# A change to a kernel

A Trainium2 kernel in Tile for eight cores. Each change is traced through the code before it is run; then its result is given, and at the end why.

## The reference

~~~python
import math
import jax
import jax.numpy as jnp
from jax import lax
import numpy as np
D_MODEL = 2048
BATCH = 1
SEQ = 256
DEPTH = 2
N_MIXERS = 2
N_ATTN_LAYERS = (DEPTH + 1) // 2
N_CONV_LAYERS = DEPTH // 2
HEAD_DIM = 128
N_HEADS = D_MODEL // HEAD_DIM
N_KV_HEADS = 4
N_REP = N_HEADS // N_KV_HEADS
IDX_HEADS = 16
IDX_DIM = 64
TOPK_MAX = 256
Q_BLOCK = 128
CONV_WIDTH = 3
FFN_HIDDEN = int(math.ceil(8 * D_MODEL / 3 / 256) * 256)
ROPE_THETA = 10000.0
RMS_EPS = 1e-6
Q_COLS = N_HEADS * HEAD_DIM
KV_COLS = N_KV_HEADS * HEAD_DIM
QI_COLS = IDX_HEADS * IDX_DIM
ATTN_IN_COLS = Q_COLS + 2 * KV_COLS + QI_COLS + IDX_DIM + IDX_HEADS
ATTN_SPLITS = (Q_COLS, Q_COLS + KV_COLS, Q_COLS + 2 * KV_COLS,
               Q_COLS + 2 * KV_COLS + QI_COLS, Q_COLS + 2 * KV_COLS + QI_COLS + IDX_DIM)
kernel_name = "hybrid_dsa_shortconv_swiglu"
def _rmsnorm(x, g):
    xf = x.astype(jnp.float32)
    y = xf * lax.rsqrt(jnp.mean(xf * xf, axis=-1, keepdims=True) + RMS_EPS)
    return (y * g.astype(jnp.float32)).astype(x.dtype)
def _rope_tables(seq_len, dim):
    inv_freq = 1.0 / (ROPE_THETA ** (jnp.arange(0, dim, 2, dtype=jnp.float32) / dim))
    ang = jnp.arange(seq_len, dtype=jnp.float32)[:, None] * inv_freq[None, :]
    return jnp.cos(ang)[None, :, None, :], jnp.sin(ang)[None, :, None, :]
def _rope(x, cos, sin):
    xf = x.astype(jnp.float32)
    x1, x2 = jnp.split(xf, 2, axis=-1)
    out = jnp.concatenate([x1 * cos - x2 * sin, x2 * cos + x1 * sin], axis=-1)
    return out.astype(x.dtype)
def _dsa_mixer(h, w_in, q_norm, k_norm, w_out):
    B, S, _ = h.shape
    proj = h @ w_in
    q, k, v, qi, ki, wi = jnp.split(proj, ATTN_SPLITS, axis=-1)
    q = q.reshape(B, S, N_HEADS, HEAD_DIM)
    k = k.reshape(B, S, N_KV_HEADS, HEAD_DIM)
    v = v.reshape(B, S, N_KV_HEADS, HEAD_DIM)
    qi = qi.reshape(B, S, IDX_HEADS, IDX_DIM)
    ki = ki.reshape(B, S, 1, IDX_DIM)
    cos_h, sin_h = _rope_tables(S, HEAD_DIM)
    cos_i, sin_i = _rope_tables(S, IDX_DIM)
    q = _rope(_rmsnorm(q, q_norm), cos_h, sin_h)
    k = _rope(_rmsnorm(k, k_norm), cos_h, sin_h)
    qi = _rope(qi, cos_i, sin_i)
    ki = _rope(ki, cos_i, sin_i)[:, :, 0, :]
    wi = wi * (IDX_HEADS ** -0.5 * IDX_DIM ** -0.5)
    topk = min(TOPK_MAX, S // 4)
    key_pos = jnp.arange(S)
    batch_idx = jnp.arange(B)[:, None, None]
    scale = HEAD_DIM ** -0.5
    def block(qb):
        start = qb * Q_BLOCK
        tq = start + jnp.arange(Q_BLOCK)
        qi_b = lax.dynamic_slice_in_dim(qi, start, Q_BLOCK, axis=1)
        wi_b = lax.dynamic_slice_in_dim(wi, start, Q_BLOCK, axis=1)
        q_b = lax.dynamic_slice_in_dim(q, start, Q_BLOCK, axis=1)
        rel = jax.nn.relu(jnp.einsum('bqhd,bsd->bqhs', qi_b, ki).astype(jnp.float32))
        idx_score = jnp.einsum('bqhs,bqh->bqs', rel, wi_b.astype(jnp.float32))
        causal = key_pos[None, None, :] <= tq[None, :, None]
        idx_score = jnp.where(causal, idx_score, -jnp.inf)
        _, sel = lax.top_k(idx_score, topk)
        k_sel = k[batch_idx, sel]
        v_sel = v[batch_idx, sel]
        q_g = q_b.reshape(B, Q_BLOCK, N_KV_HEADS, N_REP, HEAD_DIM)
        logits = jnp.einsum('bqgrd,bqkgd->bqgrk', q_g, k_sel).astype(jnp.float32) * scale
        valid = (sel <= tq[None, :, None])[:, :, None, None, :]
        p = jax.nn.softmax(jnp.where(valid, logits, -jnp.inf), axis=-1).astype(v.dtype)
        o = jnp.einsum('bqgrk,bqkgd->bqgrd', p, v_sel)
        return o.reshape(B, Q_BLOCK, N_HEADS * HEAD_DIM)
    o = lax.map(block, jnp.arange(S // Q_BLOCK))
    o = jnp.transpose(o, (1, 0, 2, 3)).reshape(B, S, N_HEADS * HEAD_DIM)
    return o @ w_out
def _shortconv_mixer(h, w_in, conv_w, w_out):
    proj = h @ w_in
    b_gate, c_gate, u = jnp.split(proj, 3, axis=-1)
    z = c_gate * u
    zp = jnp.pad(z, ((0, 0), (CONV_WIDTH - 1, 0), (0, 0)))
    y = conv_w[0] * zp[:, :-2] + conv_w[1] * zp[:, 1:-1] + conv_w[2] * zp[:, 2:]
    return (b_gate * y) @ w_out
def _swiglu(h, w_gate, w_up, w_down):
    return (jax.nn.silu(h @ w_gate) * (h @ w_up)) @ w_down
def setup_float32(seed: int = 0) -> dict:
    key = jax.random.key(0)
    ks = jax.random.split(key, 16)
    f32 = jnp.float32
    def w(k, shape, fan_in):
        return jax.random.normal(k, shape, f32) * (fan_in ** -0.5)
    def gain(k, shape):
        return 1.0 + 0.02 * jax.random.normal(k, shape, f32)
    na, nc = N_ATTN_LAYERS, N_CONV_LAYERS
    return {
        "x": jax.random.normal(ks[0], (BATCH, SEQ, D_MODEL), f32),
        "attn_norm": gain(ks[1], (na, D_MODEL)),
        "attn_w_in": w(ks[2], (na, D_MODEL, ATTN_IN_COLS), D_MODEL),
        "attn_q_norm": gain(ks[3], (na, HEAD_DIM)),
        "attn_k_norm": gain(ks[4], (na, HEAD_DIM)),
        "attn_w_out": w(ks[5], (na, N_HEADS * HEAD_DIM, D_MODEL), N_HEADS * HEAD_DIM),
        "conv_norm": gain(ks[6], (nc, D_MODEL)),
        "conv_w_in": w(ks[7], (nc, D_MODEL, 3 * D_MODEL), D_MODEL),
        "conv_w": w(ks[8], (nc, CONV_WIDTH, D_MODEL), CONV_WIDTH),
        "conv_w_out": w(ks[9], (nc, D_MODEL, D_MODEL), D_MODEL),
        "ffn_norm": gain(ks[10], (DEPTH, D_MODEL)),
        "ffn_w_gate": w(ks[11], (DEPTH, D_MODEL, FFN_HIDDEN), D_MODEL),
        "ffn_w_up": w(ks[12], (DEPTH, D_MODEL, FFN_HIDDEN), D_MODEL),
        "ffn_w_down": w(ks[13], (DEPTH, FFN_HIDDEN, D_MODEL), FFN_HIDDEN),
    }
def reference_float32(x, attn_norm, attn_w_in, attn_q_norm, attn_k_norm, attn_w_out,
              conv_norm, conv_w_in, conv_w, conv_w_out,
              ffn_norm, ffn_w_gate, ffn_w_up, ffn_w_down):
    for i in range(DEPTH):
        j = i // N_MIXERS
        if i % N_MIXERS == 0:
            x = x + _dsa_mixer(_rmsnorm(x, attn_norm[j]), attn_w_in[j], attn_q_norm[j],
                               attn_k_norm[j], attn_w_out[j])
        else:
            x = x + _shortconv_mixer(_rmsnorm(x, conv_norm[j]), conv_w_in[j], conv_w[j], conv_w_out[j])
        x = x + _swiglu(_rmsnorm(x, ffn_norm[i]), ffn_w_gate[i], ffn_w_up[i], ffn_w_down[i])
    return x
_drawn_inputs = setup_float32
def setup_float32(seed=0):
    import zlib
    import numpy as np
    out = dict(_drawn_inputs(seed))
    spreads = {}
    factors = {'attn_q_norm': 8.0, 'attn_k_norm': 8.0, 'conv_norm': 2.828, 'ffn_norm': 3.277}
    for name, (base, spread) in spreads.items():
        noise = np.random.default_rng([zlib.crc32(name.encode()), seed]).standard_normal(out[name].shape)
        drawn = base * np.exp(spread * noise) if base else spread * noise
        out[name] = jnp.asarray(drawn.astype(out[name].dtype))
    for name, factor in factors.items():
        out[name] = (out[name] * factor).astype(out[name].dtype)
    return out
def setup_inputs():
    return {k: jnp.asarray(v).astype(jnp.bfloat16) for k, v in setup_float32(0).items()}
def reference(**inputs):
    out = reference_float32(**{k: v.astype(jnp.float32) for k, v in inputs.items()})
    return jax.tree.map(lambda v: v.astype(jnp.bfloat16), out)
~~~

## The kernel

This version passes the check below.

~~~python
import numpy as np
import concourse.bass as bass
from concourse import mybir
BF = mybir.dt.bfloat16
F32 = mybir.dt.float32
ACT = mybir.ActivationFunctionType
OP = mybir.AluOpType
AX = mybir.AxisListType
G8 = [list(range(8))]
ALL = ("core_a", "core_b", "hbm")
NEG = -1.0e30
EPS = 1e-6
def input_shard_spec():
    return {
        "attn_w_out": (None, None, ALL),
        "conv_w": (None, None, ALL),
        "conv_norm": (None, ALL),
        "conv_w_out": (None, None, ALL),
        "ffn_norm": (None, ALL),
        "ffn_w_gate": (None, None, ALL),
        "ffn_w_up": (None, None, ALL),
        "ffn_w_down": (None, None, ALL),
    }
def _tables():
    def cs(dim):
        inv = 1.0 / (np.float32(10000.0) ** (np.arange(0, dim, 2, dtype=np.float32) / np.float32(dim)))
        ang = np.arange(256, dtype=np.float32)[:, None] * inv[None, :].astype(np.float32)
        return np.cos(ang).astype(np.float32), np.sin(ang).astype(np.float32)
    ch, sh = cs(128)
    ci, si = cs(64)
    tab = np.concatenate([ch, sh, ci, -si, si], axis=1)
    return np.ascontiguousarray(tab.reshape(2, 128, 224).transpose(1, 0, 2)).astype(np.float32)
def kernel(tc, ins, outs):
    nc = tc.nc
    out = outs[0]
    sync = mybir.DependencyInfo(mybir.DependencyClass.Sync, mybir.DependencyReason.DATA)
    pid = nc.sync.partition_id()
    grp = pid // 2
    wdmas = []
    ncoll = [0]
    def coll(outs_, ins_, pattern, kind, inc=16, **kw):
        ncoll[0] += 1
        with tc.collective(replica_groups=G8, shared_outs=[outs_], sems=1, stream=f"c{ncoll[0] % 12}") as cc:
            cc.remote_dma_broadcast_einops(outs_, ins_, remote_sem=cc.sems[0], **{kind: pattern}, **kw)
            cc.wait_inc(cc.sems[0], inc, acquire=[outs_])
    def wload(dst, src, depth=3, slow=False):
        d = nc.sync.dma_start(out=dst, in_=src, allow_slow_non_contiguous=True) if slow else \
            nc.sync.dma_start(out=dst, in_=src)
        if len(wdmas) >= depth:
            tc.add_manual_dep(d.ins, wdmas[-depth].ins.name, sync, reason="throttle")
        wdmas.append(d)
        return d
    with (
        tc.sbuf_pool(name="const", bufs=1) as cp,
        tc.sbuf_pool(name="wts", bufs=1) as wp,
        tc.sbuf_pool(name="act", bufs=1) as ap,
        tc.psum_pool(name="psum", bufs=1) as pp,
        tc.manual_schedule(engines={mybir.EngineType.PE, mybir.EngineType.Activation, mybir.EngineType.DVE}),
    ):
        def ps(tag, bufs, dtype=F32, name=None):
            n = 512 if dtype == F32 else 1024
            return pp.tile([128, n], dtype, tag=tag, bufs=bufs, name=name or tag)
        tab_d = nc.inline_tensor(_tables(), name="ropetab")
        wsel_d = nc.inline_tensor(np.ascontiguousarray(np.broadcast_to(np.eye(16, dtype=np.float32), (128, 16, 16))),
                                  name="headpick")
        idn_d = nc.inline_tensor(np.eye(128, dtype=np.float32), name="identity")
        fill = cp.tile([128, 512], BF, name="fill")
        nc.vector.memset(fill[:], 0.0)
        gains = cp.tile([28, 128], BF, name="gains")
        nc.scalar.dma_start(out=gains[0:16, :], in_=ins["attn_norm"][0].rearrange("(k p) -> k p", p=128))
        ident_b = cp.tile([128, 128], BF, name="ident_b")
        ident_f = cp.tile([128, 128], F32, name="ident_f")
        nc.scalar.dma_start(out=ident_f[:], in_=idn_d[:])
        ones_f = cp.tile([128, 128], F32, name="ones_f")
        nc.vector.memset(ones_f[:], 1.0)
        pfill = pp.tile([128, 512], F32, name="pfill")
        def keep_warm(n, after=None):
            for _ in range(n):
                i = nc.tensor.matmul(pfill[:], lhsT=fill[:, 0:128], rhs=fill[:], start=True, stop=True)
                if after is not None:
                    tc.add_manual_dep(i.ins, after.ins.name, sync, reason="pace")
        keep_warm(8)
        caus_b = cp.tile([128, 128], BF, name="caus_b")
        nc.gpsimd.memset(caus_b[:], 0.0)
        nc.gpsimd.affine_select(out=caus_b[:], in_=caus_b[:], pattern=[[-1, 128]], compare_op=OP.is_ge,
                                fill=NEG, base=0, channel_multiplier=1)
        nc.vector.tensor_copy(ident_b[:], ident_f[:])
        mhalf = cp.tile([128, 3], F32, name="mhalf")
        nc.vector.memset(mhalf[:], -0.5)
        warm = cp.tile([128, 4], F32, name="warm")
        nc.scalar.activation(warm[:, 0:3], mhalf[:], ACT.Exp)
        wsend = cp.tile([128, 2], BF, name="wsend")
        nc.vector.memset(wsend[:], 0.0)
        wrecv = cp.tile([128, 8, 2], BF, name="wrecv")
        coll(wrecv[:], wsend[:], "R p f -> S p R f", "repeat")
        gT = cp.tile([128, 28], F32, name="gT")
        agf = gT[:, 0:16]
        fg = gT[:, 16:20].rearrange("p (l j) -> p l j", l=2)
        cg = gT[:, 20:22]
        cwf = gT[:, 22:28].rearrange("p (w j) -> p w j", w=3)
        m_t = [cp.tile([128, 6, 128], BF, name=f"m{t}") for t in range(2)]
        wo = wp.tile([128, 16, 256], BF, name="wo")
        def gu_tiles(layer, cs=range(8)):
            return ([wp.tile([128, 2, 768], BF, tag="gua", bufs=8, name=f"gua{layer}_{c}") for c in cs],
                    [wp.tile([128, 2, 704], BF, tag="gub", bufs=8, name=f"gub{layer}_{c}") for c in cs])
        def dn_tiles(layer):
            return ([wp.tile([128, 5, 256], BF, tag="dn", bufs=8, name=f"dn{layer}_{r}") for r in range(8)],
                    wp.tile([128, 4, 256], BF, tag="dnx", bufs=1, name=f"dnx{layer}"))
        def load_gu(layer, tiles):
            for half, a, b, u in ((0, 0, 384, 384), (1, 384, 704, 384)):
                for c in range(8):
                    for o, w in ((0, "ffn_w_gate"), (u, "ffn_w_up")):
                        wload(tiles[half][c][:, :, o:o + b - a],
                              ins[w][layer, c * 256:(c + 1) * 256, a:b].rearrange("(k p) f -> p k f", p=128), 4)
        def load_dn(layer, tiles):
            full, rest = tiles
            w = ins["ffn_w_down"][layer]
            for r in range(8):
                d = nc.sync.dma_start(out=rest[16 * r:16 * r + 16],
                                      in_=w[r * 704 + 640:(r + 1) * 704, :].rearrange("(j p) f -> p j f", p=16))
                if r == 0:
                    tc.add_manual_dep(d.ins, wdmas[-4].ins.name, sync, reason="throttle")
            for r in range(8):
                wload(full[r][:], w[r * 704:r * 704 + 640, :].rearrange("(i p) f -> p i f", p=128), 2 + layer)
        xres = ap.tile([128, 2, 256], F32, name="xres")
        def newton_rsqrt(v, n, tagp, pool):
            I32 = mybir.dt.int32
            k = 0.703952253
            y = pool.tile([128, n], F32, tag=tagp + "y", bufs=2, name="nry")
            a = pool.tile([128, n], F32, tag=tagp + "a", bufs=2, name="nra")
            hv = pool.tile([128, n], F32, tag=tagp + "h", bufs=2, name="nrh")
            nc.vector.tensor_scalar(y[:].bitcast(I32), v.bitcast(I32), 1, None, OP.logical_shift_right)
            nc.vector.tensor_scalar(y[:].bitcast(I32), y[:].bitcast(I32), -1.0, float(0x5F1FFFF9), OP.mult, OP.add)
            nc.vector.tensor_scalar(hv[:], v, 0.5 * k * k, None, OP.mult)
            for w, c in ((v, 2.38924456), (hv[:], 1.5)):
                nc.vector.scalar_tensor_tensor(a[:], y[:], y[:, 0:1], w, OP.mult, OP.mult)
                nc.vector.scalar_tensor_tensor(y[:], a[:], c, y[:], OP.subtract, OP.mult)
            return y, k
        def proj_out(w, src, t, mid=None):
            p = ps("mm", 2)
            for j in range(2):
                for kt in range(16):
                    nc.tensor.matmul(p[:, j * 128:(j + 1) * 128], lhsT=w[:, kt, j * 128:(j + 1) * 128],
                                     rhs=src[:, kt // 2, (kt % 2) * 128:(kt % 2) * 128 + 128],
                                     start=(kt == 0), stop=(kt == 15))
                if j == 0 and mid:
                    mid()
            xr = xres[:, :, t * 128:(t + 1) * 128]
            nc.vector.tensor_tensor(xr, p[:, 0:256].rearrange("p (j f) -> p j f", j=2), xr, OP.add)
        def xpre(gain, t):
            xr = xres[:, :, t * 128:(t + 1) * 128]
            msg = ap.tile([128, 258], BF, tag="msg", bufs=2, name="msg")
            sq = ap.tile([128, 2, 128], F32, tag="sq", bufs=1, name="sq")
            nc.scalar.activation(sq[:], xr, ACT.Square)
            for j in range(2):
                nc.vector.tensor_scalar(msg[:, j * 128:(j + 1) * 128], xr[:, j], gain[:, j:j + 1], None, OP.mult)
            return msg, sq
        def xgo(msg, sq):
            p = ps("tp", 2)
            for j in range(2):
                nc.tensor.matmul(p[:, 0:1], lhsT=sq[:, j], rhs=ones_f[:, 0:1], start=(j == 0), stop=(j == 1))
            nc.vector.tensor_copy(msg[:, 256:257], p[:, 0:1])
            nc.vector.tensor_tensor(msg[:, 257:258], p[:, 0:1], msg[:, 256:257], OP.subtract)
            ev = ap.tile([128, 8, 258], BF, tag="xg", bufs=2, name="xg")
            coll(ev[:], msg[:], "R p f -> S p R f", "repeat")
            return ev
        def xstat(ev):
            ss = ap.tile([128, 1], F32, tag="ss", bufs=2, name="ss")
            nc.vector.tensor_reduce(ss[:], ev[:, :, 256:258], AX.XY, OP.add)
            nc.vector.tensor_scalar(ss[:], ss[:], 1.0 / 2048, EPS, OP.mult, OP.add)
            ry, c = newton_rsqrt(ss[:], 1, "nc", ap)
            dg = ap.tile([128, 128], F32, tag="dg", bufs=2, name="dg")
            nc.vector.tensor_scalar(dg[:], ident_f[:], ry[:, 0:1], c, OP.mult, OP.mult)
            return dg
        def xbc(dg):
            pb = ps("tp", 2)
            nc.tensor.matmul(pb[:, 0:128], lhsT=ones_f[:], rhs=dg[:], start=True, stop=True)
            rsb = ap.tile([128, 128], F32, tag="rsb", bufs=2, name="rsb")
            nc.vector.tensor_copy(rsb[:], pb[:, 0:128])
            return rsb
        def mmk(p, w_of, ev):
            for kt in range(16):
                nc.tensor.matmul(p, lhsT=w_of(kt), rhs=ev[:, kt // 2, (kt % 2) * 128:(kt % 2) * 128 + 128],
                                 start=(kt == 0), stop=(kt == 15))
        def hid_mm(gu, ev, i, mid=None):
            p = ps("acc", 3)
            half, c0 = (0, i * 128) if i < 3 else (1, (i - 3) * 128)
            if i < 5:
                for j in range(2):
                    mmk(p[:, j * 128:(j + 1) * 128],
                        lambda kt: gu[half][kt // 2][:, kt % 2, j * 384 + c0:j * 384 + c0 + 128], ev)
                    if j == 0 and mid:
                        mid()
            else:
                mmk(p[:, 0:128], lambda kt: gu[1][kt // 2][:, kt % 2, 256:384], ev)
            return p
        def hid_act(p, rsb, m, i):
            gs = ap.tile([128, 2, 128], F32, tag="gs", bufs=3, name="gs")
            sl = ap.tile([128, 128], F32, tag="sl", bufs=2, name="sl")
            if i < 5:
                rb = rsb[:].unsqueeze(1).broadcast_to([128, 2, 128])
                nc.vector.tensor_tensor(gs[:], p[:, 0:256].rearrange("p (j f) -> p j f", j=2), rb, OP.mult)
                nc.scalar.activation(sl[:], gs[:, 0], ACT.Silu)
                nc.vector.tensor_tensor(m[:, i], sl[:], gs[:, 1], OP.mult)
            else:
                nc.vector.tensor_tensor(gs[:, 0], p[:, 0:128], rsb[:], OP.mult)
                nc.scalar.activation(sl[64:128], gs[0:64, 0], ACT.Silu)
                nc.vector.tensor_tensor(m[64:128, 5], sl[64:128], gs[64:128, 0], OP.mult)
        def tail_cols(gu):
            for c in range(8):
                nc.vector.tensor_copy(gu[1][c][:, :, 320:384], gu[1][c][:, :, 640:704])
        def hid_head(gu, ev, m, dg):
            rsb = []
            h0 = hid_mm(gu, ev, 0)
            h1 = hid_mm(gu, ev, 1, lambda: rsb.append(xbc(dg)))
            hid_act(h0, rsb[0], m, 0)
            hid_act(h1, rsb[0], m, 1)
            return rsb[0]
        oT = [None, None]
        e = [None, None]
        with tc.sbuf_pool(name="attn", bufs=1) as tp:
            xt = [tp.tile([128, 2048], BF, name=f"xt{t}") for t in range(2)]
            xhi = tp.tile([128, 16, 256], BF, name="xhi")
            xlo = tp.tile([128, 16, 256], BF, name="xlo")
            widx = tp.tile([128, 16, 208], BF, name="widx")
            wqkv = tp.tile([128, 16, 512], BF, name="wqkv")
            wi_r = ins["attn_w_in"][0].rearrange("(k p) c -> p k c", p=128)
            for h in range(2):
                for t in range(2):
                    nc.sync.dma_start(out=xt[t][:, h * 1024:(h + 1) * 1024],
                                      in_=ins["x"][0, t * 128:(t + 1) * 128, h * 1024:(h + 1) * 1024])
                kk = slice(8 * h, 8 * h + 8)
                wload(widx[:, kk, 0:128], wi_r[:, kk, bass.ds(pid * 128 + 3072, 128)], 4)
                wload(widx[:, kk, 128:208], wi_r[:, kk, 4096:4176], 4)
            wsel = tp.tile([128, 2, 16], F32, name="wsel")
            wload(wsel[:], wsel_d[:, bass.ds(pid * 2, 2)], 6)
            tabi = tp.tile([128, 2, 96], F32, name="tabi")
            wload(tabi[:], tab_d[:, :, 128:224], 6)
            tabh = tp.tile([128, 2, 128], F32, name="tabh")
            wload(tabh[:], tab_d[:, :, 0:128], 6)
            qkn = tp.tile([128, 2, 128], BF, name="qkn")
            wload(qkn[:, 0], ins["attn_q_norm"][0:1, :].broadcast_to([128, 128]), 6)
            wload(qkn[:, 1], ins["attn_k_norm"][0:1, :].broadcast_to([128, 128]), 6)
            wv_loads = []
            for h in range(4):
                kk = slice(4 * h, 4 * h + 4)
                wload(wqkv[:, kk, 0:256], wi_r[:, kk, bass.ds(pid * 256, 256)], 4)
                wload(wqkv[:, kk, 256:384], wi_r[:, kk, bass.ds(grp * 128 + 2048, 128)], 4)
            for h in range(4):
                kk = slice(4 * h, 4 * h + 4)
                wv_loads.append(wload(wqkv[:, kk, 384:512], wi_r[:, kk, bass.ds(grp * 128 + 2560, 128)], 4))
            xsh = tp.tile([128, 2, 256], BF, name="xsh")
            wload(xsh[:], ins["x"][0][:, bass.ds(pid * 256, 256)].rearrange("(t p) f -> p t f", p=128), 4)
            nc.sync.dma_start(out=gains[16:20, :], in_=ins["ffn_norm"].rearrange("l (j p) -> (l j) p", p=128))
            nc.sync.dma_start(out=gains[20:22, :], in_=ins["conv_norm"][0].rearrange("(j p) -> j p", p=128))
            nc.sync.dma_start(out=gains[22:28, :], in_=ins["conv_w"][0].rearrange("w (j p) -> (w j) p", p=128))
            for h in range(4):
                wload(wo[:, 4 * h:4 * h + 4],
                      ins["attn_w_out"][0, h * 512:(h + 1) * 512].rearrange("(k p) f -> p k f", p=128), 4)
            gu0 = gu_tiles(0)
            dn0 = dn_tiles(0)
            load_gu(0, gu0)
            load_dn(0, dn0)
            causal = tp.tile([128, 2, 256], F32, name="causal")
            nc.gpsimd.memset(causal[:], 0.0)
            for t in range(2):
                nc.gpsimd.affine_select(out=causal[:, t], in_=causal[:, t], pattern=[[-1, 256]], compare_op=OP.is_ge,
                                        fill=NEG, base=t * 128, channel_multiplier=1)
            sel = tp.tile([128, 16], F32, name="sel")
            nc.vector.tensor_reduce(sel[:], ident_f[:].rearrange("q (r p) -> q p r", p=16), AX.X, OP.add)
            pg = ps("acc", 3, BF)
            nc.tensor.transpose(pg[:, 0:16], gains[0:16, :], ident_b[0:16, 0:16])
            nc.vector.tensor_copy(gT[:, 0:16], pg[:, 0:16])
            pidx = [ps("acc", 3, name=f"pidx{t}") for t in range(2)]
            ms = tp.tile([128, 2], F32, name="ms")
            rs = tp.tile([128, 2], F32, name="rs")
            msn = tp.tile([128, 2], F32, name="msn")
            emsn = tp.tile([128, 2], F32, name="emsn")
            rsk = tp.tile([16, 2, 128], F32, name="rsk")
            pows = []
            def stats(t):
                nc.scalar.activation(xt[t][:], xt[t][:], ACT.Square, accum_out=ms[:, t:t + 1])
                nc.vector.tensor_scalar(msn[:, t:t + 1], ms[:, t:t + 1], 1.0 / 2048, EPS, OP.mult, OP.add)
                pows.append(nc.gpsimd.tensor_tensor(rs[:, t:t + 1], msn[:, t:t + 1], mhalf[:, 0:1], OP.pow))
            def stats_diag(t):
                nc.vector.tensor_scalar(emsn[:, t:t + 1], msn[:, t:t + 1], EPS, None, OP.mult)
                dg = ap.tile([128, 128], F32, tag="dg", bufs=2, name="dg")
                nc.vector.tensor_scalar(dg[:], ident_f[:], rs[:, t:t + 1], None, OP.mult)
                return dg
            def stats_row(t, dg):
                pb = ps("tp", 2)
                nc.tensor.matmul(pb[0:16, 0:128], lhsT=ones_f[:, 0:16], rhs=dg[:], start=True, stop=True)
                nc.scalar.copy(rsk[:, t], pb[0:16, 0:128])
            def idx_mm(c, ts=(0, 1)):
                for kt in range(2 * c, 2 * c + 2):
                    for t in ts:
                        for i, xs in enumerate((xhi, xlo)):
                            nc.tensor.matmul(pidx[t][:, 0:208], lhsT=xs[:, kt, t * 128:(t + 1) * 128], rhs=widx[:, kt],
                                             start=(kt == 0 and i == 0), stop=(kt == 15 and i == 1))
            def split_t(c):
                p = ps(("tp", "mm")[c % 2], 2, BF)
                pv = p[:, 0:512].rearrange("p (k t f) -> p k t f", k=2, t=2)
                for k in range(2):
                    kt = c * 2 + k
                    for t in range(2):
                        nc.tensor.transpose(pv[:, k, t], xt[t][:, kt * 128:(kt + 1) * 128], ident_b[:])
                for k in range(2):
                    kt = c * 2 + k
                    nc.scalar.activation(xhi[:, kt], p[:, k * 256:(k + 1) * 256], ACT.Copy, scale=agf[:, kt:kt + 1])
                for k in range(2):
                    kt = c * 2 + k
                    nc.vector.scalar_tensor_tensor(xlo[:, kt], p[:, k * 256:(k + 1) * 256], agf[:, kt:kt + 1], xhi[:, kt],
                                                   OP.mult, OP.subtract)
            for c in range(4):
                split_t(c)
            keep_warm(4)
            idx_mm(0)
            idx_mm(1)
            for c in range(4, 8):
                split_t(c)
            for c in range(2, 6):
                idx_mm(c)
            for t in range(2):
                idx_mm(6, (t,))
                idx_mm(7, (t,))
            qiT = tp.tile([128, 256], F32, name="qiT")
            kiT = tp.tile([128, 256], F32, name="kiT")
            pqkv = [ps("acc", 3, name=f"pqkv{t}") for t in range(2)]
            qT = tp.tile([128, 2, 256], F32, name="qT")
            kT = tp.tile([128, 256], F32, name="kT")
            vv = tp.tile([128, 2, 128], BF, name="vv")
            wio, sc, rl, sca = [], [], [], []
            for t in range(2):
                n = 128 * (t + 1)
                wio.append(tp.tile([128, 2], F32, name=f"wio{t}"))
                sc.append(tp.tile([128, n], F32, name=f"sc{t}"))
                rl.append(tp.tile([128, 2, n], F32, name=f"rl{t}"))
                sca.append(tp.tile([128, n], F32, name=f"sca{t}"))
            def qk_mm(t, k0, k1):
                for kt in range(k0, k1):
                    for xs in (xhi, xlo):
                        nc.tensor.matmul(pqkv[t][:, 0:384], lhsT=xs[:, kt, t * 128:(t + 1) * 128], rhs=wqkv[:, kt, 0:384],
                                         start=(kt == 0 and xs is xhi), stop=(kt == 15 and xs is xlo))
            def v_mm(t):
                pv = ps("tp", 2)
                for kt in range(16):
                    nc.tensor.matmul(pv[:, 0:128], lhsT=xhi[:, kt, t * 128:(t + 1) * 128], rhs=wqkv[:, kt, 384:512],
                                     start=(kt == 0), stop=(kt == 15))
                nc.scalar.activation(vv[:, t], pv[:, 0:128], ACT.Copy, scale=rs[:, t:t + 1])
            def idx_rope(t):
                ri = tp.tile([128, 3, 64], F32, tag="ri", bufs=2, name="ri")
                r2 = tp.tile([128, 3, 64], F32, tag="r2", bufs=2, name="r2")
                pv = pidx[t][:, 0:192].rearrange("p (h f) -> p h f", h=3)
                cosb = tabi[:, t, 0:32].unsqueeze(1).broadcast_to([128, 6, 32])
                nc.vector.tensor_tensor(ri[:].rearrange("p h (a f) -> p (h a) f", a=2),
                                        pidx[t][:, 0:192].rearrange("p (h f) -> p h f", f=32), cosb, OP.mult)
                nsin = tabi[:, t, 32:64].unsqueeze(1).broadcast_to([128, 3, 32])
                psin = tabi[:, t, 64:96].unsqueeze(1).broadcast_to([128, 3, 32])
                nc.vector.tensor_tensor(r2[:, :, 0:32], pv[:, :, 32:64], nsin, OP.mult)
                nc.vector.tensor_tensor(r2[:, :, 32:64], pv[:, :, 0:32], psin, OP.mult)
                nc.vector.tensor_tensor(ri[:], ri[:], r2[:], OP.add)
                rk = tp.tile([128, 2, 64], F32, tag="rk", bufs=2, name="rk")
                nc.vector.tensor_copy(rk[:], ri[:, 2:3].broadcast_to([128, 2, 64]))
                wj = tp.tile([128, 2, 16], F32, tag="wj", bufs=2, name="wj")
                nc.vector.tensor_tensor(wj[:], pidx[t][:, 192:208].unsqueeze(1).broadcast_to([128, 2, 16]), wsel[:], OP.mult)
                nc.vector.tensor_reduce(wio[t][:], wj[:], AX.X, OP.add)
                return ri, rk
            def idx_tr(t, ri, rk):
                pt, pk = ps("mm", 2), ps("tp", 2)
                nc.tensor.transpose(pk[:, 0:128], rk[:].rearrange("p h f -> p (h f)"), ident_f[:])
                nc.tensor.transpose(pt[:, 0:128], ri[:, 0:2].rearrange("p h f -> p (h f)"), ident_f[:])
                nc.scalar.copy(kiT[:, t * 128:(t + 1) * 128], pk[:, 0:128])
                nc.scalar.copy(qiT[:, t * 128:(t + 1) * 128], pt[:, 0:128])
            def idx_scores(t):
                n = 128 * (t + 1)
                for h in range(2):
                    pscr = ps(("tp", "mm")[h], 2)
                    nc.tensor.matmul(pscr[:, 0:n], lhsT=qiT[64 * h:64 * h + 64, t * 128:(t + 1) * 128],
                                     rhs=kiT[64 * h:64 * h + 64, 0:n], start=True, stop=True)
                    nc.scalar.activation(rl[t][:, h], pscr[:, 0:n], ACT.Relu)
                nc.vector.scalar_tensor_tensor(sc[t][:], rl[t][:, 0], wio[t][:, 0:1], causal[:, t, 0:n], OP.mult, OP.add)
                i = nc.vector.scalar_tensor_tensor(sc[t][:], rl[t][:, 1], wio[t][:, 1:2], sc[t][:], OP.mult, OP.add)
                if t == 0:
                    tc.add_manual_dep(wv_loads[0].ins, i.ins.name, sync, reason="exchange first")
                coll(sca[t][:], sc[t][:], "R (S p) f -> S (R p) f", "rearrange")
            reds = [tp.tile([16, 128 * (t + 1)], F32, name=f"red{t}") for t in range(2)]
            def topk_mm(t):
                n = 128 * (t + 1)
                prs = ps("mm", 2)
                nc.tensor.matmul(prs[0:16, 0:n], lhsT=sel[:], rhs=sca[t][:], start=True, stop=True)
                return prs
            def topk_red(t, prs):
                n = 128 * (t + 1)
                nc.vector.tensor_tensor(reds[t][:], prs[0:16, 0:n], rsk[:, 0:t + 1].rearrange("p a f -> p (a f)"), OP.mult)
            def topk(t):
                n = 128 * (t + 1)
                red = reds[t]
                for r in range(8):
                    src = red[:]
                    m8 = tp.tile([16, 8], F32, tag="m8", bufs=2, name="m8")
                    nc.vector.max(m8[:], src)
                    mr = nc.vector.match_replace(red[:], m8[:], src, -3.0e38)
                    yield
                mloc = tp.tile([16, n], BF, name=f"mloc{t}")
                nc.vector.tensor_scalar(mloc[:], red[:], -2.0e38, NEG, OP.is_gt, OP.mult)
                mall = tp.tile([128, n], BF, name=f"mall{t}")
                coll(mall[:], mloc[:], "R p f -> S (R p) f", "repeat")
                masks[t] = mall
                yield
            masks = [None, None]
            plvs = [None, None]
            def rope(t):
                n = 128 * (t + 1)
                pq = pqkv[t]
                qss = tp.tile([128, 3], F32, tag="qss", bufs=2, name="qss")
                jq = tp.tile([128, 3, 128], F32, tag="jq", bufs=1, name="jq")
                for h in range(3):
                    nc.scalar.activation(jq[:, h], pq[:, h * 128:(h + 1) * 128], ACT.Square, accum_out=qss[:, h:h + 1])
                yield
                rstd = tp.tile([128, 3], F32, tag="rstd", bufs=2, name="rstd")
                nc.vector.tensor_scalar(qss[:], qss[:], 1.0 / 128, emsn[:, t:t + 1], OP.mult, OP.add)
                nc.gpsimd.tensor_tensor(rstd[:], qss[:], mhalf[:], OP.pow)
                rq = tp.tile([128, 3, 2, 64], F32, tag="rq", bufs=2, name="rq")
                r2 = tp.tile([128, 3, 2, 64], F32, tag="rq2", bufs=1, name="rq2")
                pv = pq[:, 0:384].rearrange("p (h a f) -> p h a f", h=3, a=2)
                nc.vector.tensor_tensor(rq[:], pv, gt[:, t, :, 0:2], OP.mult)
                yield
                nc.vector.tensor_tensor(r2[:, :, 0], pv[:, :, 1], gt[:, t, :, 2], OP.mult)
                nc.vector.tensor_tensor(r2[:, :, 1], pv[:, :, 0], gt[:, t, :, 3], OP.mult)
                yield
                nc.vector.tensor_tensor(rq[:], rq[:], r2[:], OP.add)
                rqs = tp.tile([128, 3, 128], F32, tag="rqs", bufs=2, name="rqs")
                for h in range(3):
                    nc.scalar.activation(rqs[:, h], rq[:, h].rearrange("p a f -> p (a f)"), ACT.Copy, scale=rstd[:, h:h + 1])
                yield
                pt = ps("mm", 2)
                for h in range(3):
                    nc.tensor.transpose(pt[:, h * 128:(h + 1) * 128], rqs[:, h], ident_f[:])
                nc.scalar.copy(kT[:, t * 128:(t + 1) * 128], pt[:, 256:384])
                nc.scalar.copy(qT[:, :, t * 128:(t + 1) * 128], pt[:, 0:256].rearrange("p (h f) -> p h f", h=2))
                yield
                pl = ps("acc", 3)
                plv = pl[:].rearrange("p (h f) -> p h f", h=2)
                for h in range(2):
                    nc.tensor.matmul(plv[:, h, 0:n], lhsT=qT[:, h, t * 128:(t + 1) * 128], rhs=kT[:, 0:n],
                                     start=(h == 0), stop=False, skip_group_check=True)
                    nc.tensor.matmul(plv[:, h, t * 128:n], lhsT=ident_b[:], rhs=caus_b[:], start=False, stop=False,
                                     skip_group_check=True)
                plvs[t] = plv
                yield
            def softmax(t):
                n = 128 * (t + 1)
                plv = plvs[t]
                for h in range(2):
                    nc.tensor.matmul(plv[:, h, 0:n], lhsT=ident_b[:], rhs=masks[t][:], start=False, stop=(h == 1),
                                     skip_group_check=True)
                nmx = tp.tile([128, 6], F32, tag="nmx", bufs=2, name="nmx")
                nc.vector.tensor_reduce(nmx[:, 0:2], plv[:, :, 0:n], AX.X, OP.max, negate=True)
                pe = tp.tile([128, 2, 256], BF, tag="pe", bufs=2, name="pe")
                for h in range(2):
                    nc.scalar.activation(pe[:, h, 0:n], plv[:, h, 0:n], ACT.Exp, bias=nmx[:, h:h + 1],
                                         accum_out=nmx[:, 2 + h:3 + h])
                yield
                nc.vector.reciprocal(nmx[:, 4:6], nmx[:, 2:4])
                pT = tp.tile([128, t + 1, 2, 128], BF, name=f"pT{t}")
                p = ps("tp", 2, BF)
                pb = tp.tile([128, 2, 256], BF, tag="pb", bufs=2, name="pb")
                for h in range(2):
                    nc.vector.tensor_scalar(pb[:, h, 0:n], pe[:, h, 0:n], nmx[:, 4 + h:5 + h], None, OP.mult)
                    for k in range(t + 1):
                        nc.tensor.transpose(p[:, (2 * k + h) * 128:(2 * k + h + 1) * 128], pb[:, h, k * 128:(k + 1) * 128],
                                            ident_b[:])
                nc.scalar.copy(pT[:].rearrange("p k h f -> p (k h f)"), p[:, 0:2 * n])
                yield
                po = ps("mm", 2)
                for k in range(t + 1):
                    nc.tensor.matmul(po[:, 0:256], lhsT=vv[:, k], rhs=pT[:, k].rearrange("p h f -> p (h f)"),
                                     start=(k == 0), stop=(k == t))
                om = ap.tile([128, 256], BF, tag="om", bufs=2, name="om")
                nc.scalar.copy(om[:], po[:, 0:256])
                ev = ap.tile([128, 8, 256], BF, tag="og", bufs=2, name="og")
                coll(ev[:], om[:], "R p f -> S p R f", "repeat")
                oT[t] = ev
                yield
            stats(0)
            qkx = tp.tile([128, 2, 2, 128], F32, name="qkx")
            for g, sg in ((0, 1.0), (1, -1.0)):
                for a, f in ((0, float(128 ** -0.5)), (1, 1.0)):
                    nc.scalar.activation(qkx[:, g, a], qkn[:, a], ACT.Copy, scale=sg * f)
            gt = tp.tile([128, 2, 3, 4, 64], F32, name="gt")
            def rope_tables(t):
                for h, a in ((0, 0), (1, 0), (2, 1)):
                    cos, sin = tabh[:, t, 0:64], tabh[:, t, 64:128]
                    nc.gpsimd.tensor_tensor(gt[:, t, h, 0:2], cos.unsqueeze(1).broadcast_to([128, 2, 64]),
                                            qkx[:, 0, a].rearrange("p (c f) -> p c f", c=2), OP.mult)
                    nc.gpsimd.tensor_tensor(gt[:, t, h, 2], sin, qkx[:, 1, a, 64:128], OP.mult)
                    nc.gpsimd.tensor_tensor(gt[:, t, h, 3], sin, qkx[:, 0, a, 0:64], OP.mult)
            rope_tables(0)
            keep_warm(2)
            rr0 = idx_rope(0)
            idx_tr(0, *rr0)
            rr1 = idx_rope(1)
            qk_mm(0, 0, 1)
            idx_scores(0)
            dg0 = stats_diag(0)
            qk_mm(0, 1, 2)
            idx_tr(1, *rr1)
            qk_mm(0, 2, 4)
            idx_scores(1)
            stats_row(0, dg0)
            stats(1)
            rope_tables(1)
            qk_mm(0, 4, 7)
            topk_red(0, topk_mm(0))
            k0, k1 = topk(0), topk(1)
            r0, r1 = rope(0), rope(1)
            s0, s1 = softmax(0), softmax(1)
            qk_mm(0, 7, 16)
            next(k0), next(k0), next(k0)
            dg1 = stats_diag(1)
            next(k0)
            next(r0)
            stats_row(1, dg1)
            prs1 = topk_mm(1)
            next(k0), next(k0)
            next(r0), next(k0), next(r0), next(k0), next(k0)
            v_mm(0)
            pg2 = ps("mm", 2, BF)
            nc.tensor.transpose(pg2[:, 0:28], gains[:, :], ident_b[0:28, 0:28])
            nc.scalar.copy(gT[:, 16:28], pg2[:, 16:28])
            for j in range(2):
                p = ps("tp", 2, BF)
                for t in range(2):
                    nc.tensor.transpose(p[:, t * 128:(t + 1) * 128], xsh[:, t, j * 128:(j + 1) * 128], ident_b[:])
                nc.scalar.copy(xres[:, j], p[:, 0:256])
            next(r0)
            topk_red(1, prs1)
            next(k1)
            qk_mm(1, 0, 6)
            next(r0)
            qk_mm(1, 6, 8)
            next(r0)
            next(k1)
            next(s0)
            next(k1)
            qk_mm(1, 8, 12)
            next(s0)
            qk_mm(1, 12, 13)
            next(s0)
            qk_mm(1, 13, 16)
            next(r1)
            next(k1), next(k1), next(k1), next(k1)
            next(r1), next(r1), next(r1)
            next(k1), next(k1)
            v_mm(1)
            keep_warm(5)
            proj_out(wo, oT[0], 0)
            xm = xpre(fg[:, 0], 0)
            next(r1)
            e[0] = xgo(*xm)
            next(r1)
            next(s1)
            keep_warm(4)
            h0 = hid_mm(gu0, e[0], 0, lambda: next(s1))
            dga = xstat(e[0])
            rsb = []
            next(s1)
            h1 = hid_mm(gu0, e[0], 1, lambda: rsb.append(xbc(dga)))
            rsba = rsb[0]
            hid_act(h0, rsba, m_t[0], 0)
            hid_act(h1, rsba, m_t[0], 1)
        with tc.sbuf_pool(name="tail", bufs=1, reuse_waits="tile") as qp:
            def send5(m):
                g = qp.tile([128, 4, 128], BF, tag="mg5", bufs=2, name="mg5")
                coll(g[:], m[64:128, 5], "R (j p) f -> S (R p) j f", "repeat", sizes={"j": 4})
                return g
            def sendm(m, a, b):
                g = qp.tile([128, 8, b - a, 128], BF, tag=f"mg{a}", bufs=2, name=f"mg{a}")
                coll(g[:], m[:, a:b], "R p i f -> S p R i f", "repeat")
                return g
            def ktiles(dn, g5, ga, gb):
                full, rest = dn
                for g, i0, n in ((ga, 0, 3), (None, 0, 0), (gb, 3, 2)):
                    if g is None:
                        for j in range(4):
                            yield rest[:, j], g5[:, j]
                    for i in range(n):
                        for r in range(8):
                            yield full[r][:, i0 + i], g[:, r, i]
            def down(dn, g, t):
                p = ps("mm", 2)
                for i, (w, h) in enumerate(ktiles(dn, *g)):
                    for j in range(2):
                        nc.tensor.matmul(p[:, j * 128:(j + 1) * 128], lhsT=w[:, j * 128:(j + 1) * 128], rhs=h,
                                         start=(i == 0 and j == 0), stop=(i == 43 and j == 1), skip_group_check=True)
                xr = xres[:, :, t * 128:(t + 1) * 128]
                nc.vector.tensor_tensor(xr, p[:, 0:256].rearrange("p (j f) -> p j f", j=2), xr, OP.add)
            def down_tok(dn, g, a, b):
                p = ps("mm", 2)
                for i, (w, h) in enumerate(ktiles(dn, *g)):
                    nc.tensor.matmul(p[:, 0:b - a], lhsT=h, rhs=w[:, a:b], start=(i == 0), stop=(i == 43))
                return p
            def hid(gu, ev, rsb, m, i):
                hid_act(hid_mm(gu, ev, i), rsb, m, i)
            ci = [qp.tile([128, 4, 3, 256], BF, name=f"ci{c}") for c in range(4)]
            ci_r = ins["conv_w_in"][0].rearrange("(k p) c -> p k c", p=128)
            for c in range(4):
                for j in range(3):
                    wload(ci[c][:, :, j], ci_r[:, 4 * c:4 * c + 4, bass.ds(pid * 256 + 2048 * j, 256)])
            co = qp.tile([128, 16, 256], BF, name="co")
            for h in range(2):
                wload(co[:, 8 * h:8 * h + 8],
                      ins["conv_w_out"][0, h * 1024:(h + 1) * 1024].rearrange("(k p) f -> p k f", p=128))
            gr = gu_tiles(1, range(4, 8))
            gu1 = ([qp.tile([128, 2, 768], BF, name=f"gua1_{c}") for c in range(4)] + gr[0],
                   [qp.tile([128, 2, 704], BF, name=f"gub1_{c}") for c in range(4)] + gr[1])
            load_gu(1, gu1)
            dn1 = dn_tiles(1)
            load_dn(1, dn1)
            z = qp.tile([128, 2, 258], F32, name="z")
            nc.gpsimd.memset(z[:, :, 0:2], 0.0)
            ma, mb = m_t
            hid(gu0, e[0], rsba, ma, 2)
            gaa = sendm(ma, 0, 3)
            tail_cols(gu0)
            proj_out(wo, oT[1], 1)
            x = xpre(fg[:, 0], 1)
            h = hid_mm(gu0, e[0], 3)
            e[1] = xgo(*x)
            hid_act(h, rsba, ma, 3)
            hid(gu0, e[0], rsba, ma, 5)
            g5a = send5(ma)
            h = hid_mm(gu0, e[0], 4)
            dgb = xstat(e[1])
            hid_act(h, rsba, ma, 4)
            gba = sendm(ma, 3, 5)
            rsbb = hid_head(gu0, e[1], mb, dgb)
            hid(gu0, e[1], rsbb, mb, 2)
            gab = sendm(mb, 0, 3)
            down(dn0, (g5a, gaa, gba), 0)
            x = xpre(cg, 0)
            h = hid_mm(gu0, e[1], 5)
            e[0] = xgo(*x)
            hid_act(h, rsbb, mb, 5)
            g5b = send5(mb)
            hid(gu0, e[1], rsbb, mb, 3)
            h = hid_mm(gu0, e[1], 4)
            dga = xstat(e[0])
            hid_act(h, rsbb, mb, 4)
            gbb = sendm(mb, 3, 5)
            bys = [None, None]
            def conv_cu(ev, t, j, mid=None):
                p = ps("acc", 3)
                for a in range(2):
                    mmk(p[:, a * 128:(a + 1) * 128],
                        lambda kt: ci[kt // 4][:, kt % 4, 1 + a, j * 128:(j + 1) * 128], ev)
                    if a == 0 and mid:
                        mid()
                return p
            def conv_z(p, rsb, t, j):
                rb = rsb[:].unsqueeze(1).broadcast_to([128, 2, 128])
                cu = ap.tile([128, 2, 128], F32, tag="gs", bufs=3, name="cu")
                nc.vector.tensor_tensor(cu[:], p[:, 0:256].rearrange("p (j f) -> p j f", j=2), rb, OP.mult)
                nc.vector.tensor_tensor(z[:, j, 2 + t * 128:2 + (t + 1) * 128], cu[:, 0], cu[:, 1], OP.mult)
            def conv_y(y, t, j):
                zz = z[:, j, t * 128:t * 128 + 130]
                nc.vector.tensor_scalar(y[:, j], zz[:, 0:128], cwf[:, 0, j:j + 1], None, OP.mult)
                nc.vector.scalar_tensor_tensor(y[:, j], zz[:, 1:129], cwf[:, 1, j:j + 1], y[:, j], OP.mult, OP.add)
                nc.vector.scalar_tensor_tensor(y[:, j], zz[:, 2:130], cwf[:, 2, j:j + 1], y[:, j], OP.mult, OP.add)
            def conv(ev, t, dg, late=False, mid=None):
                y = qp.tile([128, 2, 128], F32, tag="y", bufs=2, name="y")
                p0 = conv_cu(ev, t, 0)
                rs_ = []
                if not late:
                    rs_.append(xbc(dg))
                p1 = conv_cu(ev, t, 1, (lambda: rs_.append(xbc(dg))) if late else None)
                rsb = rs_[0]
                conv_z(p0, rsb, t, 0)
                conv_y(y, t, 0)
                conv_z(p1, rsb, t, 1)
                conv_y(y, t, 1)
                p = ps("acc", 3)
                for j in range(2):
                    mmk(p[:, j * 128:(j + 1) * 128], lambda kt: ci[kt // 4][:, kt % 4, 0, j * 128:(j + 1) * 128], ev)
                if mid:
                    mid()
                rb = rsb[:].unsqueeze(1).broadcast_to([128, 2, 128])
                bb = ap.tile([128, 2, 128], F32, tag="gs", bufs=3, name="bb")
                nc.vector.tensor_tensor(bb[:], p[:, 0:256].rearrange("p (j f) -> p j f", j=2), rb, OP.mult)
                by = ap.tile([128, 256], BF, tag="om", bufs=2, name="by")
                nc.vector.tensor_tensor(by[:].rearrange("p (j f) -> p j f", j=2), bb[:], y[:], OP.mult)
                bg = ap.tile([128, 8, 256], BF, tag="og", bufs=2, name="bg")
                coll(bg[:], by[:], "R p f -> S p R f", "repeat")
                return bg
            xtok = [None, None]
            def tok(t):
                p = ps("tp", 2)
                for j in range(2):
                    nc.tensor.transpose(p[:, j * 128:(j + 1) * 128], xres[:, j, t * 128:(t + 1) * 128], ident_f[:])
                xtok[t] = qp.tile([128, 256], F32, name=f"xk{t}")
                nc.scalar.copy(xtok[t][:], p[:, 0:256])
            bys[0] = conv(e[0], 0, dga)
            down(dn0, (g5b, gab, gbb), 1)
            x1 = xpre(cg, 1)
            def go1():
                e[1] = xgo(*x1)
            proj_out(co, bys[0], 0, go1)
            x = xpre(fg[:, 1], 0)
            keep_warm(3)
            e[0] = xgo(*x)
            dgb = xstat(e[1])
            dgs = []
            bys[1] = conv(e[1], 1, dgb, True, lambda: dgs.append(xstat(e[0])))
            dga = dgs[0]
            def store(p, t, a, b):
                fm = ap.tile([128, 256], BF, tag="om", bufs=2, name="fm")
                nc.vector.tensor_tensor(fm[:, a:b], p[:, 0:b - a], xtok[t][:, a:b], OP.add)
                fo = qp.tile([128, 8, b - a], BF, tag=f"fo{a}{b}", bufs=1, name="fo")
                coll(fo[:], fm[:, a:b], "R p f -> S p R f", "repeat")
                nc.scalar.dma_start(out=out[0, t * 128:(t + 1) * 128, :].rearrange("p (r f) -> p r f", r=8)[:, :, a:b],
                                    in_=fo[:])
            rsba = hid_head(gu1, e[0], ma, dga)
            hid(gu1, e[0], rsba, ma, 2)
            gaa = sendm(ma, 0, 3)
            proj_out(co, bys[1], 1)
            x = xpre(fg[:, 1], 1)
            tail_cols(gu1)
            h = hid_mm(gu1, e[0], 3)
            e[1] = xgo(*x)
            hid_act(h, rsba, ma, 3)
            hid(gu1, e[0], rsba, ma, 5)
            g5a = send5(ma)
            tok(0)
            tok(1)
            h = hid_mm(gu1, e[0], 4)
            dgb = xstat(e[1])
            hid_act(h, rsba, ma, 4)
            gba = sendm(ma, 3, 5)
            rsbb = hid_head(gu1, e[1], mb, dgb)
            hid(gu1, e[1], rsbb, mb, 2)
            gab = sendm(mb, 0, 3)
            hid(gu1, e[1], rsbb, mb, 5)
            g5b = send5(mb)
            hid(gu1, e[1], rsbb, mb, 3)
            hid(gu1, e[1], rsbb, mb, 4)
            gbb = sendm(mb, 3, 5)
            store(down_tok(dn1, (g5a, gaa, gba), 0, 256), 0, 0, 256)
            for a in (0, 128):
                store(down_tok(dn1, (g5b, gab, gbb), a, a + 128), 1, a, a + 128)
~~~

## The check

Each version is built for the chip and then run in the instruction-level simulator with its race detector on. The run must end, and the outputs must be finite and agree with the reference within bounds. A version can fail by a data race, a semaphore race, a deadlock, NaN or inf, wrong values, a read of memory that it has not written, or a refusal by the build. The simulator fills memory that was never written with NaN and refuses most reads of bytes that still belong to an earlier tile. Tile gives a tile its slot at its first write; tiles of one tag take their slots in the order in which the code first writes them, while other ready work may be reordered; a deadlock over slots is found when the kernel is built.

## Change 1, to the kernel above

~~~diff
--- before.py
+++ after.py
@@ -73,6 +73,8 @@
         nc.scalar.dma_start(out=ident_f[:], in_=idn_d[:])
         ones_f = cp.tile([128, 128], F32, name="ones_f")
         nc.vector.memset(ones_f[:], 1.0)
+        ones_b = cp.tile([128, 1], BF, name="ones_b")
+        nc.vector.memset(ones_b[:], 1.0)
         pfill = pp.tile([128, 512], F32, name="pfill")
         def keep_warm(n, after=None):
             for _ in range(n):
@@ -150,7 +152,7 @@
         def xpre(gain, t):
             xr = xres[:, :, t * 128:(t + 1) * 128]
             msg = ap.tile([128, 258], BF, tag="msg", bufs=2, name="msg")
-            sq = ap.tile([128, 2, 128], F32, tag="sq", bufs=1, name="sq")
+            sq = ap.tile([128, 2, 128], BF, tag="sq", bufs=1, name="sq")
             nc.scalar.activation(sq[:], xr, ACT.Square)
             for j in range(2):
                 nc.vector.tensor_scalar(msg[:, j * 128:(j + 1) * 128], xr[:, j], gain[:, j:j + 1], None, OP.mult)
@@ -158,15 +160,14 @@
         def xgo(msg, sq):
             p = ps("tp", 2)
             for j in range(2):
-                nc.tensor.matmul(p[:, 0:1], lhsT=sq[:, j], rhs=ones_f[:, 0:1], start=(j == 0), stop=(j == 1))
-            nc.vector.tensor_copy(msg[:, 256:257], p[:, 0:1])
-            nc.vector.tensor_tensor(msg[:, 257:258], p[:, 0:1], msg[:, 256:257], OP.subtract)
+                nc.tensor.matmul(p[:, 0:1], lhsT=sq[:, j], rhs=ones_b[:], start=(j == 0), stop=(j == 1))
+            nc.vector.tensor_copy(msg[:, 256:258].bitcast(F32), p[:, 0:1])
             ev = ap.tile([128, 8, 258], BF, tag="xg", bufs=2, name="xg")
             coll(ev[:], msg[:], "R p f -> S p R f", "repeat")
             return ev
         def xstat(ev):
             ss = ap.tile([128, 1], F32, tag="ss", bufs=2, name="ss")
-            nc.vector.tensor_reduce(ss[:], ev[:, :, 256:258], AX.XY, OP.add)
+            nc.vector.tensor_reduce(ss[:], ev[:].bitcast(F32)[:, :, 128:129], AX.XY, OP.add)
             nc.vector.tensor_scalar(ss[:], ss[:], 1.0 / 2048, EPS, OP.mult, OP.add)
             ry, c = newton_rsqrt(ss[:], 1, "nc", ap)
             dg = ap.tile([128, 128], F32, tag="dg", bufs=2, name="dg")
~~~

### Trace

1. The diff, hunk by hunk.
 - Const pool: a new tile `ones_b` `[128, 1]` BF with a VectorE memset to 1.0.
 - `xpre`: `sq` goes from F32 to BF under the same tag, one slot.
 - `xgo`: the two matmuls take `rhs=ones_b[:]`. The copy plus subtract become one `tensor_copy` into `msg[:, 256:258].bitcast(F32)`.
 - `xstat`: the reduce reads `ev[:].bitcast(F32)[:, :, 128:129]`.

2. `ones_b`: is it written before its first read, and does it fit? `nc.vector.memset(ones_b[:], 1.0)` fills all 128 rows before `keep_warm(8)`. The first reader is the first `xgo`, after `proj_out(wo, oT[0], 0)`. Tile derives the wait. Growth is one padded sliver, while `sq` falls from 1024 to 512 bytes per partition. Closed.

3. Are the matmul operands legal? For j = 0, `lhsT=sq[:, 0]` is `[128, 128]` BF and `rhs=ones_b[:]` is `[128, 1]` BF: K = 128, M = 128, N = 1, both in SBUF and of one dtype. Output `p[:, 0:1]` is F32 in one bank of tag "tp". j = 0 has `start=True` and j = 1 `stop=True`, with no other group in that tile between them. Accumulation stays in FP32 PSUM, so the low-precision question does not arise. `ones_f` keeps its readers in `xbc` and `stats_row`.

4. Does rounding the squares to bf16 hurt? ScalarE computes in FP32 and writes `sq` rounded, at most about 2^-8 relative per square. All terms are positive, so the sum over 2048 squares carries at most about 2^-8 and typically far less through averaging. The rsqrt halves it. These norms feed bf16 matmuls, and top-k uses `stats`, not `xgo`. Closed on values.

5. Sender layout. `msg` rows are 258 × 2 = 516 bytes, or 129 words. Columns 256:258 start at byte 512, and 512 / 4 = 128. The view is therefore word 128 of a 129-word row: one FP32 per partition, aligned, with no partial row. The source is PSUM F32, read by VectorE, and the destination is SBUF; the copy is legal. The removed subtract read `msg[:, 256:257]` and PSUM; nothing else waited on it. `xpre` writes columns 0:128 and 128:256 and the copy writes 256:258, so all 258 are written before `coll`. Closed.

6. Receiver layout. `ev` is `[128, 8, 258]` BF. Rank r starts at byte 516r: 0 for r = 0, 1548 for r = 3, 3612 for r = 7, all multiples of 4. In FP32 it is `[128, 8, 129]`, and word 128 of rank 3 is bytes 1548 + 512 = 2060, exactly bf16 columns 256 and 257 of that rank. The reduce takes 8 × 1 values over XY into `ss` `[128, 1]`. Before, the sum was hi + lo over 16 values; now it is 8 full values, the same quantity. `acquire=[outs_]` covers all of `ev`, so the reinterpreted read stays within the acquired bytes. Closed.

7. Does the transfer preserve the word? `coll(ev[:], msg[:], "R p f -> S p R f", "repeat")` has BF on both sides, so no cast appears, and both halves move as bytes. The low half of an FP32 sum viewed as bf16 can, however, have exponent bits all ones, a NaN pattern, about once in 256 values. Does arithmetic ever read those columns as bf16? `mmk` and `hid_mm` read `(kt % 2) * 128` up to column 255. `conv_cu` and `conv` go through `mmk` as well. Only `xstat` reads word 128, and it reads FP32. No computed value sees the pattern. Whether the simulator inspects a DMA's payload for NaN in its declared dtype is not shown by any line, so this remains a risk, not a finding.

8. Slots and order. `msg` and `xg` keep two slots, and "tp" is taken once per `xgo` as before. `sq` has one slot: the next `xpre` must wait for the previous `xgo`'s matmuls, and each `xpre` precedes its own `xgo` in the code with no second `xpre` between. For example, `x = xpre(fg[:, 1], 0)` follows `proj_out(co, bys[0], 0, go1)`, whose `mid` already ran the previous `xgo`. No cycle. Collective counts and streams do not change.

9. Is the bank reading safe? The single `tensor_copy` reads `p` after the j = 1 matmul under Tile's dependency, with one fewer PSUM access than before. No collision.

10. Weighing. No certain fault was found. The riskiest new access is the FP32 read of `ev`, closed by the 516-byte stride and `acquire=[outs_]`. The residual doubts are a finite check on the bf16 payload and the builder's handling of a width-changing bitcast. The forecast is a pass, with NaN on the way as the main alternative.

Verdict before the run: it passes the check (chance of passing: 73 in 100).

### Result

The version produced NaN or inf.

~~~text
concourse.bass_interp.WorkerFailure: Worker process crashed during simulation: 7 (exit code 1), 8 (exit code 1)
Worker 7 raised bass_rust.NonfiniteError: msg_847 has 1 nan elements, 0.0030281007751937986%
(The other workers' errors are in this exception's `raised`, and on stderr.)
~~~

## Trying a fix

Step 7 named this as its open risk: one NaN among the 128 × 258 = 33024 bf16 elements of `msg` is 0.003028%, the printed share on worker 7. The repair must move FP32 word 128 as FP32; typing the `coll` of `xgo` keeps the single copy.

~~~diff
--- before.py
+++ after.py
@@ -164,5 +164,5 @@
             nc.vector.tensor_copy(msg[:, 256:258].bitcast(F32), p[:, 0:1])
             ev = ap.tile([128, 8, 258], BF, tag="xg", bufs=2, name="xg")
-            coll(ev[:], msg[:], "R p f -> S p R f", "repeat")
+            coll(ev[:].bitcast(F32), msg[:].bitcast(F32), "R p f -> S p R f", "repeat")
             return ev
         def xstat(ev):
~~~

Both sides become 129-word rows with the same 516 bytes and counts. Word 128 is a finite sum; each other word takes its exponent from a finite odd bf16 column, so it is finite too, and the matmuls still read every received column as bf16. The risk is a check that follows the tile's declared dtype, or `shared_outs` and `acquire` handling a widened view badly. Space is unchanged. A pass is more likely. Chance of passing: 76 in 100.

The patched version passed the check.

The pass confirms that a BF tile may stay BF when both views in `coll` are FP32. It quiets the check: the same bytes travel, and nothing was run on a chip. It gives up the bf16 check of the send's even columns. The forecast's "every received column" is false: `mmk` reads columns 0 to 255, not 256 and 257. "Must" is too strong: a split into two bf16 values would also do.

## Why change 1 failed

A `repeat` send such as this one is judged finite under the dtype of its access pattern: the run passed with `msg` still declared BF and only the views changed. The rule comes from the message and this pass. Before the change the sum went as two real bf16 values, high and remainder. On a chip the same bytes move without a cast and only `xstat` reads the word, as FP32, so only the checker objects.

The trace in hindsight. Step 7 had the deciding fact and did not use it. It worked out "a NaN pattern, about once in 256 values", then closed with "this remains a risk, not a finding", leaving open whether the send's payload is inspected. The stated check already fails a version for NaN, and the send's views were plainly BF.

The step also never multiplied its rate. `xgo` runs six times on each core, so there are 6 × 128 × 8 = 6,144 sums, about 24 such patterns if the low bits are spread evenly; one is enough. Exponent bits all ones are a NaN only where the fraction is not zero, and otherwise an infinity, which the check also refuses; the step called them all NaN. Step 10 repeated the doubt and forecast a pass regardless. It also named the FP32 read of `ev` as the riskiest new access. That read stands unchanged in the patched version, which passes; only the views given to the send differ.

Step 5 called the copy legal by alignment, size and memory space and did not ask how its bytes read as bf16 in the send. Its remark that "nothing else waited on it" was also wrong, though harmless: the send read column 257, which the subtract wrote, and now depends on the copy instead. The deciding parts of steps 2, 6 and 8, the strides, byte offsets and slot order, hold.

To carry over. When a bitcast packs FP32 words into a bf16 tile that is then sent, read each half under the dtype of the send's access pattern and multiply the chance of a NaN or infinity pattern by the number of words sent, since one NaN element was enough to stop this run.
